# A change to a kernel

A Trainium2 kernel in Tile. Each change is traced through the code before it is run; then its result is given, and at the end why.

## The inputs

From the reference program:

~~~python
D_MODEL = 1024
BATCH = 1
SEQ = 256
DEPTH = 1
CHUNK = 64
HEAD_DIM = 64
FOX_HEADS = 8
HGRN_HEADS = 8
FOX_WIDTH = FOX_HEADS * HEAD_DIM
HGRN_WIDTH = HGRN_HEADS * HEAD_DIM
N_BRANCHES = 2
Q_BLOCK = 128
N_EXPERTS = 16
N_GROUPS = 4
EXPERTS_PER_GROUP = N_EXPERTS // N_GROUPS
TOP_K = 2
D_EXPERT = D_MODEL
MOE_BLOCK = 512
LN_EPS = 1e-5
RMS_EPS = 1e-6
MASK_VALUE = -1e30
ALPHA = (2 * DEPTH) ** 0.25
BETA = (8 * DEPTH) ** -0.25
IN_SIZES = (FOX_WIDTH, FOX_WIDTH, FOX_WIDTH, FOX_HEADS, HGRN_WIDTH, HGRN_WIDTH, HGRN_WIDTH, HGRN_WIDTH, N_BRANCHES * D_MODEL)
N_IN = sum(IN_SIZES)
VALUE_SLOTS = (2, 6)
FOX_F_SLOT = 3
kernel_name = 'hybrid_fox_hgrn2_grouped_moe_deepnorm'
_drawn_inputs = setup_inputs
def setup_inputs(seed: int = 0) -> dict:
    key = jax.random.key(seed)
    ks = jax.random.split(key, 24)
    nrm = jax.random.normal
    f32 = jnp.float32
    col_scale = jnp.concatenate([jnp.full((s,), BETA if i in VALUE_SLOTS else 1.0, f32) for i, s in enumerate(IN_SIZES)])
    fox_f_off = sum(IN_SIZES[:FOX_F_SLOT])
    b_in = 0.02 * nrm(ks[4], (DEPTH, N_IN), f32)
    b_in = b_in.at[:, fox_f_off:fox_f_off + FOX_HEADS].add(jnp.linspace(1.0, 4.0, FOX_HEADS))
    return {
        'x': nrm(ks[0], (BATCH, SEQ, D_MODEL), f32),
        'ln_in_g': 1.0 + 0.02 * nrm(ks[1], (D_MODEL,), f32),
        'ln_in_b': 0.02 * nrm(ks[2], (D_MODEL,), f32),
        'w_in': nrm(ks[3], (DEPTH, D_MODEL, N_IN), f32) * D_MODEL ** -0.5 * col_scale,
        'b_in': b_in,
        'w_fox_branch': nrm(ks[5], (DEPTH, FOX_WIDTH, D_MODEL), f32) * FOX_WIDTH ** -0.5 * BETA,
        'hgrn_lb_logits': 0.1 * nrm(ks[6], (DEPTH, HGRN_WIDTH), f32),
        'hgrn_norm_g': 1.0 + 0.02 * nrm(ks[7], (DEPTH, HGRN_WIDTH), f32),
        'w_hgrn_branch': nrm(ks[8], (DEPTH, HGRN_WIDTH, D_MODEL), f32) * HGRN_WIDTH ** -0.5 * BETA,
        'w_mix_out': nrm(ks[9], (DEPTH, D_MODEL, D_MODEL), f32) * D_MODEL ** -0.5 * BETA,
        'b_mix_out': 0.02 * nrm(ks[10], (DEPTH, D_MODEL), f32),
        'ln1_g': 1.0 + 0.02 * nrm(ks[11], (DEPTH, D_MODEL), f32),
        'ln1_b': 0.02 * nrm(ks[12], (DEPTH, D_MODEL), f32),
        'router_w': nrm(ks[13], (D_MODEL, N_EXPERTS), f32) * D_MODEL ** -0.5,
        'router_b': 0.01 * nrm(ks[14], (N_EXPERTS,), f32),
        'expert_w1': nrm(ks[15], (DEPTH, N_EXPERTS, D_MODEL, D_EXPERT), f32) * D_MODEL ** -0.5,
        'expert_w3': nrm(ks[16], (DEPTH, N_EXPERTS, D_MODEL, D_EXPERT), f32) * D_MODEL ** -0.5 * BETA,
        'expert_w2': nrm(ks[17], (DEPTH, N_EXPERTS, D_EXPERT, D_MODEL), f32) * D_EXPERT ** -0.5 * BETA,
        'ln2_g': 1.0 + 0.02 * nrm(ks[18], (DEPTH, D_MODEL), f32),
        'ln2_b': 0.02 * nrm(ks[19], (DEPTH, D_MODEL), f32),
    }
def setup_inputs(seed=0):
    import zlib
    import numpy as np
    out = dict(_drawn_inputs(seed))
    spreads = {}
    factors = {'hgrn_norm_g': 22.971,
     'ln2_g': 24.3,
     'ln2_b': 23.848,
     'b_mix_out': 2.724,
     'router_b': 2.692}
    for name, (base, spread) in spreads.items():
        noise = np.random.default_rng([zlib.crc32(name.encode()), seed]).standard_normal(out[name].shape)
        drawn = base * np.exp(spread * noise) if base else spread * noise
        out[name] = __import__('jax').numpy.asarray(drawn.astype(out[name].dtype))
    for name, factor in factors.items():
        out[name] = (out[name] * factor).astype(out[name].dtype)
    return out
~~~

## The kernel

This version passes the check below. Parts that the changes do not touch are left out, as marked.

~~~python
from contextlib import ExitStack
import numpy as np
import concourse.bass as bass
import concourse.tile as tile
from concourse import mybir
from concourse._compat import with_exitstack
F32 = mybir.dt.float32
F32R = mybir.dt.float32r
I32 = mybir.dt.int32
AF = mybir.ActivationFunctionType
OP = mybir.AluOpType
AX = mybir.AxisListType.X
ET = mybir.EngineType
PSUM = bass.MemoryType.PSUM
T, D, NE, S = 256, 1024, 16, 64
# ... lines 16 to 22 left out
for _name, _w in (("ing", 8), ("inb", 8), ("id", 128), ("bhf", 4), ("bhq", 4), ("bq", 4), ("bk", 4), ("bg", 16),
                  ("lb", 4), ("g1", 8), ("b1", 8), ("wff", 64), ("wr", 128), ("u", 256),
# ... lines 25 to 36 left out
def trunk(ctx: ExitStack, tc: tile.TileContext, x, cst_d, rows_d, wf, we, lvl_d, out):
    nc = tc.nc
    V, A, G, PE = nc.vector, nc.scalar, nc.gpsimd, nc.tensor
    def pool(name, bufs=1, **kw):
# ... lines 41 to 45 left out
    const = ctx.enter_context(tc.tile_pool(name="const", bufs=1))
    X = ctx.enter_context(tc.tile_pool(name="x", bufs=1))
    HI = ctx.enter_context(tc.tile_pool(name="hi", bufs=4))
    ring = ctx.enter_context(tc.tile_pool(name="ring", bufs=5))
    GP = tc.alloc_tile_pool(name="gp", bufs=1)
    P2 = tc.alloc_tile_pool(name="p2", bufs=1)
    P1 = tc.alloc_tile_pool(name="p1", bufs=4, side="right")
    PB = tc.alloc_tile_pool(name="pb", bufs=1, side="right")
    ps = ctx.enter_context(tc.tile_pool(name="ps", bufs=1, space=PSUM))
    ctx.enter_context(tc.manual_schedule(engines={ET.PE, ET.Activation, ET.DVE, ET.Pool}))
    def bank(tag, shape, name=None):
        return ps.tile(shape, F32, name=name or tag, tag=tag, bufs={"g": 4, "s": 2, "o": 2}[tag])
    xraw = X.tile([128, 2, D], F32, name="raw")
# ... lines 59 to 81 left out
    def C(name):
        a, b = _C[name]
        return cst[:, a:b]
# ... lines 85 to 87 left out
    ident, U, iota = C("id"), C("u"), C("io")
    tri = U[:, 0:128]
    ones_c = U[:, 128:256]
    eps_in = const.tile([128, 2], F32, name="eps")
    sm = const.tile([128, 96], F32, name="sm")
    hst = [P2.tile([128, 384], F32, name=f"hst{i}") for i in range(2)]
    V.memset(hst[0], 0.0)
    V.memset(eps_in[:, 0:1], LN_EPS)
    V.memset(eps_in[:, 1:2], RMS_EPS)
    G.memset(hst[1], 0.0)
    A.activation(sm[:, 90:91], eps_in[:, 0:1], AF.Exp)
    wp = bank("s", [128, 384])
    def warm(n, w):
        for _ in range(n):
            PE.matmul(wp[:, 0:w], hst[0][:, 0:128], hst[0][:, 0:w], start=True, stop=True)
    warm(11, 128)
    def mvs(tt):
        return sm[:, 48 + 2 * tt:50 + 2 * tt]
    def stats(tt, c, src, n=256):
        V.bn_stats(sm[:, 24 * tt + 6 * c:24 * tt + 6 * c + 6], src)
    def ln_scale(tt, n):
        mv = mvs(tt)
        V.bn_aggr(mv, sm[:, 24 * tt:24 * tt + 6 * n])
        A.activation(mv[:, 1:2], mv[:, 1:2], AF.Sqrt, bias=eps_in[:, 0:1])
        V.reciprocal(mv[:, 1:2], mv[:, 1:2])
        return mv
# ... lines 114 to 118 left out
    def prep(u):
# ... lines 120 to 122 left out
        hi = HI.tile([128, 512], F32R, name="hi", tag="hi")
        lo = HI.tile([128, 512], F32R, name="lo", tag="lo")
        if u in (28, 30):
            V.tensor_copy(hi, src)
        else:
            A.copy(hi, src)
        (G if on_pool(u) else V).tensor_sub(lo, src, hi.bitcast(F32))
        split[u] = hi, lo
# ... lines 131 to 133 left out
    def mm(u, tts=(0, 1)):
        i, c = u // 8, u % 8
        hi, lo = split[u]
        rh, rl = operands[i]()
        if KIND[i] == "tm":
            for tt in tts:
                if c == 0:
                    tmp[tt] = ([(bank("g", [128, 256]), 0), (bank("o", [128, 256]), 256)] if i == 14 and tt == 1
                               else [(bank("g", [128, 512]), 0)])
                t = slice(tt * 128, (tt + 1) * 128)
                for p, a in tmp[tt]:
                    b = a + 512 // len(tmp[tt])
                    PE.matmul(p, rh[:, c, t], hi[:, a:b], start=c == 0, stop=False, skip_group_check=True)
                    PE.matmul(p, rh[:, c, t], lo[:, a:b], start=False, stop=False, skip_group_check=True)
                    PE.matmul(p, rl[:, c, t], hi[:, a:b], start=False, stop=c == 7, skip_group_check=True)
                if c == 7:
                    done.append((i, tt, [p for p, _ in tmp[tt]]))
# ... lines 151 to 153 left out
        if k0 == 0:
            tmp["p"] = bank("g", [128, T])
        p = tmp["p"]
        for kk in range(4):
            k, w = k0 + kk, slice(kk * 128, (kk + 1) * 128)
            PE.matmul(p, hi[:, w], rh[:, k, :], start=k == 0, stop=False)
            PE.matmul(p, hi[:, w], rl[:, k, :], start=False, stop=False)
            PE.matmul(p, lo[:, w], rh[:, k, :], start=False, stop=k == nk - 1)
        if k0 + 4 == nk:
            done.append((i, c // 2 if nk == 8 else c, p))
# ... lines 164 to 168 left out
    def x_norm(tt, h):
        mv = mvs(tt)
        c = slice(h * 512, (h + 1) * 512)
        V.tensor_scalar(xraw[:, tt, c], xraw[:, tt, c], mv[:, 0:1], mv[:, 1:2], op0=OP.subtract, op1=OP.mult)
    xq = {}
    def x_turn(tt, j):
        p = bank("gggo"[j] if tt == 0 else "gsog"[j], [128, 2, 128])
        for i in range(2):
            k = 2 * j + i
            PE.transpose(p[:, i, :], xraw[:, tt, k * 128:(k + 1) * 128], ident)
        xq[tt, j] = p
    def x_affine(tt, j):
# ... lines 181 to 184 left out
        for i in range(2):
            k = slice(2 * j + i, 2 * j + i + 1)
            if j % 2 == 0:
                V.tensor_scalar(xt[:, i, :], p[:, i, :], C("ing")[:, k], C("inb")[:, k], op0=OP.mult, op1=OP.add)
            else:
                A.activation(xt[:, i, :], p[:, i, :], AF.Identity, bias=C("inb")[:, k], scale=C("ing")[:, k])
# ... lines 191 to 193 left out
    def x_lo(tt, j):
        at = slice(2 * j, 2 * j + 2), slice(tt * 128, (tt + 1) * 128)
        (G if j == 3 or (tt, j) == (1, 1) else V).tensor_sub(xl[:, at[0], at[1]], xq[tt, j], xh[:, at[0], at[1]].bitcast(F32))
# ... lines 197 to 202 left out
    ln_scale(0, 2)
# ... lines 204 to 220 left out
    V.bn_aggr(mvs(1), sm[:, 24:36])
# ... lines 222 to 224 left out
    A.activation(mvs(1)[:, 1:2], mvs(1)[:, 1:2], AF.Sqrt, bias=eps_in[:, 0:1])
    V.reciprocal(mvs(1)[:, 1:2], mvs(1)[:, 1:2])
# ... lines 227 to 258 left out
    resid = [lambda: (G.tensor_scalar(bA, bA, ALPHA, 0.0, op0=OP.mult, op1=OP.add),
                      G.tensor_scalar(gA, gA, ALPHA, 0.0, op0=OP.mult, op1=OP.add)),
             lambda: G.tensor_add(bA, bA, bM)]
    for tt in range(2):
        resid.append(lambda tt=tt: G.tensor_mul(xraw[:, tt, :], xraw[:, tt, :], gA))
        resid.append(lambda tt=tt: G.tensor_add(xraw[:, tt, :], xraw[:, tt, :], bA))
# ... lines 265 to 267 left out
    e0, e1 = lbt[:, 12:16], lbt[:, 16:20]
# ... lines 269 to 271 left out
    def small():
        V.tensor_tensor(e0, C("lb"), C("lb"), op=OP.subtract)
        A.activation(e0, e0, AF.Exp)
        V.reciprocal(e1, e0)
        V.tensor_mul(e0, e0, e1)
        V.tensor_tensor(lb, e0, e0, op=OP.subtract)
        V.tensor_scalar(omlb, lb, -1.0, 1.0, op0=OP.mult, op1=OP.add)
        V.tensor_scalar(nbhf, C("bhf"), -1.0, None, op0=OP.mult)
    def small2():
        wff3 = C("wff").rearrange("p (k c) -> p k c", c=8)
# ... lines 282 to 288 left out
    def p4(dt=F32, shape=(128, 4, T)):
        return P1.tile(list(shape), dt, name="p4", tag="p4")
# ... lines 291 to 297 left out
    late = {}
# ... lines 299 to 302 left out
    def ev_hf(b, p):
        A.activation(lf[:, b, :], p, AF.Sigmoid, bias=C("bhf")[:, b:b + 1])
        A.activation(hk[:, b, :], p, AF.Sigmoid, bias=nbhf[:, b:b + 1], scale=-1.0)
        V.tensor_scalar(lf[:, b, :], lf[:, b, :], omlb[:, b:b + 1], lb[:, b:b + 1], op0=OP.mult, op1=OP.add)
        V.tensor_scalar(hk[:, b, :], hk[:, b, :], omlb[:, b:b + 1], None, op0=OP.mult)
    def ev_hq(b, p):
        A.activation(hqt[:, b, :], p, AF.Sigmoid, bias=C("bhq")[:, b:b + 1])
        V.scalar_tensor_tensor(hqt[:, b, :], p, C("bhq")[:, b:b + 1], hqt[:, b, :], op0=OP.add, op1=OP.mult)
    def ev_hg(tt, p):
        if tt == 0:
            late["hgs"] = GP.tile([128, 2, 512], F32, name="hgs", tag="a")
        V.tensor_add(late["hgs"][:, tt, :], p[0], RB("bhg"))
    def hg_gate(tt):
        h = late["hgs"]
        s = P2.tile([128, 512], F32, name="sg", tag="st", bufs=4)
        A.activation(s, h[:, tt, :], AF.Sigmoid)
        G.tensor_mul(h[:, tt, :], h[:, tt, :], RB("ng"))
        G.tensor_mul(h[:, tt, :], h[:, tt, :], s)
    def ev_q(b, p):
        V.tensor_scalar(qT[:, b, :], p, C("bq")[:, b:b + 1], -0.125, op0=OP.add, op1=OP.mult)
    def ev_k(b, p):
        A.activation(kT[:, b, :], p, AF.Identity, bias=C("bk")[:, b:b + 1])
# ... lines 325 to 331 left out
    def hgrn_general(oh):
        lv = [P2.tile([128, 3, 128], F32, name="lv", tag="st", bufs=4) for _ in range(2)]
        for i in range(2):
            G.dma_start(lv[i], lvl_d[:, 3 * i:3 * i + 3, :])
        for j in range(4):
            B = P2.tile([128, T], F32, name="B", tag="b", bufs=2)
            V.tensor_tensor_scan(B, rst, lf[:, j, :], 0.0, OP.mult, OP.add)
# ... lines 339 to 341 left out
            def scores(q, k, put):
                for hh in range(2):
                    r = slice(64 * hh, 64 * hh + 64)
                    p = bank("s", [128, 256])
# ... lines 346 to 355 left out
            scores(hqt[:, j, :], hk[:, j, :], masked(ident))
            for i in range(6):
# ... lines 358 to 367 left out
                A.activation(k, k, AF.Exp, scale=-1.0)
# ... lines 369 to 385 left out
            V.tensor_scalar(q[:, 192:256], B[:, 192:256], Bc[:, 2, 63:64], None, op0=OP.add)
            V.tensor_copy(q[:, 128:192], B[:, 128:192])
            V.tensor_scalar(k[:, 0:64], dd[:, 0:64], Bc[:, 1, 63:64], None, op0=OP.add)
# ... lines 389 to 393 left out
            for hh in range(2):
                r = slice(64 * hh, 64 * hh + 64)
                st = sts[hh]
                p = bank("s", [128, 128])
# ... lines 398 to 409 left out
    def h_exps(j):
# ... lines 411 to 415 left out
        V.tensor_tensor_scan(B, rst, lf[:, j, :], 0.0, OP.mult, OP.add)
# ... lines 417 to 422 left out
        A.activation(kp, Dd, AF.Exp, scale=-1.0)
        V.tensor_add(ex[:, 0:2], r[:, 0:3:2], r[:, 1:4:2])
        V.scalar_tensor_tensor(ex[:, 2:6:3], r[:, 1:3], 2.0, r[:, 0:4:3], op0=OP.mult, op1=OP.add)
# ... lines 426 to 439 left out
    def h_scores(h):
# ... lines 441 to 443 left out
        p = bank("s", [128, 384])
# ... lines 445 to 455 left out
    def h_out(h):
        if h == 0:
            H["o"] = [bank("o", [128, 512]) for _ in range(2)]
# ... lines 459 to 465 left out
    def h_range2():
        H["pr"] = bank("g", [1, 128])
        PE.transpose(H["pr"], hrg[:, 32:33], ident)
# ... lines 469 to 475 left out
    def h_square(tt):
        H["q", tt] = sq = P2.tile([128, 512], F32, name="sq", tag="st", bufs=4)
        A.copy(sq, H["o"][tt])
        G.tensor_mul(sq, sq, sq)
    def h_sum(tt):
        V.tensor_reduce(rms[:, 8 * tt:8 * tt + 8], H["q", tt].rearrange("p (h d) -> p h d", d=64), AX, OP.add)
    def h_rms():
        A.activation(rms, rms, AF.Sqrt, bias=eps_in[:, 1:2], scale=1.0 / 64)
        V.reciprocal(rms, rms)
    def h_norm(tt):
# ... lines 486 to 488 left out
        G.tensor_mul(ot, ot, late["hgs"][:, tt, :])
    def feat_pe(ot):
        p = bank("g", [128, 4, 128])
        for j in range(4):
            PE.transpose(p[:, j, :], ot[:, j * 128:(j + 1) * 128], ident)
# ... lines 494 to 503 left out
    def f_proj():
        pf = bank("g", [16, T])
# ... lines 506 to 512 left out
    def f_turn():
        F["p"] = bank("g", [128, 2, 16])
        for tt in range(2):
            PE.transpose(F["p"][:, tt, :], F["ffs"][:, tt * 128:(tt + 1) * 128], ident[0:16, 0:16])
    def f_log():
        p = F["p"]
        f0 = f[:, 0, :].rearrange("p (a b) -> p a b", b=8)
        V.tensor_tensor(f0, p[:, :, 0:8], RB("bff")[:, None, :].to_broadcast([128, 2, 8]), op=OP.add)
        V.tensor_tensor(f0, f0, p[:, :, 8:16], op=OP.add)
# ... lines 522 to 530 left out
    def f_sum(j):
        pF = bank("g", [128, 2, 2, 128])
# ... lines 533 to 541 left out
    def f_mask(j):
        pF = F.pop(("F", j))
        nf = late["P3"].tile([128, 2, 3, 128], F32, name="nf", bufs=2)
        mk = C("mk")[:, None, :].to_broadcast([128, 2, 128])
        V.tensor_tensor(nf[:, :, 0, :], pF[:, :, 0, :], mk, op=OP.add)
        V.tensor_tensor(nf[:, :, 2, :], pF[:, :, 1, :], mk, op=OP.add)
        A.copy(nf[:, :, 1, :], pF[:, :, 0, :])
        F["n", j] = nf
    def f_scores(h):
        j, hh = h // 2, h % 2
        r = slice(64 * hh, 64 * hh + 64)
        p = bank("s", [128, 384])
# ... lines 554 to 556 left out
    def f_soft(h):
        p = F.pop(("s", h))
        nfh = F["n", h // 2][:, h % 2].rearrange("p b s -> p (b s)")
        L = late["P3"].tile([128, 384], F32, name="L", bufs=3)
        for tt, c in ((0, slice(0, 128)), (1, slice(128, 384))):
            i = slice(8 * tt + h, 8 * tt + h + 1)
            V.tensor_tensor_reduce(L[:, c], p[:, c], nfh[:, c], 1.0, 3e38, OP.add, OP.min, mn[:, i])
            A.activation(L[:, c], L[:, c], AF.Exp, bias=mn[:, i], scale=-1.0, accum_out=sums[:, i])
        F["L", h] = L
    def f_flip(h):
        L = F.pop(("L", h))
        pt = bank("s", [128, 384])
        for i in range(3):
            PE.transpose(pt[:, i * 128:(i + 1) * 128], L[:, i * 128:(i + 1) * 128], ident)
        F["t", h] = pt
    def f_probs(h):
        pts = late["P3"].tile([128, 384], F32, name="pts", bufs=2)
        A.copy(pts, F.pop(("t", h)))
        F["P", h] = pts
    def f_out(h):
        if h == 0:
            F["o"] = [bank("o", [128, 512]) for _ in range(2)]
        of, pts = F["o"], F.pop(("P", h))
# ... lines 580 to 583 left out
    def f_norm():
        V.reciprocal(rs, sums)
        for tt in range(2):
            ot = late["P3"].tile([128, 512], F32, name="ot", bufs=2)
# ... lines 588 to 591 left out
    def ev_gate(n):
        def ev(b, p):
            i = 4 * n + b
            A.activation(late["gates"][:, i, :], p, AF.Sigmoid if i >= NID else AF.Identity, bias=C("bg")[:, i:i + 1])
        return ev
    NID = 10
    def gate_bulk(a, b):
        g = late["gates"][:, a:b, :]
        A.activation(g, g, AF.Sigmoid)
    def ev_fox(b, p):
        V.tensor_mul(late["gates"][:, b, :], p, late["gates"][:, b, :])
    def ev_hgrn(b, p):
        g = late["gates"]
        V.tensor_mul(g[:, 8 + b, :], p, g[:, 8 + b, :])
        G.tensor_add(g[:, b, :], g[:, b, :], g[:, 8 + b, :])
    def mix_split(b):
        g, mh, ml = late["gates"][:, b:b + 2, :], late["mh"][:, b:b + 2, :], late["ml"][:, b:b + 2, :]
        A.copy(mh, g)
        V.tensor_sub(ml, g, mh.bitcast(F32))
    rT = {}
    def mix_add(half, tt, ps):
        for i, p in enumerate(ps):
            w = 512 // len(ps)
            c = slice(half * 512 + i * w, half * 512 + (i + 1) * w)
            V.tensor_add(xraw[:, tt, c], xraw[:, tt, c], p)
        for i in range(2):
            stats(tt, 2 * half + i, xraw[:, tt, half * 512 + i * 256:half * 512 + (i + 1) * 256])
    def mix_turn(half, tt, n=1):
        q = bank("s", [128, 4, 128])
        rT[tt] = HI.tile([128, 4, 128], F32, name="rT", tag="lo" if tt else "hi")
        for a in range(n):
            for i in range(4 // n * a, 4 // n * (a + 1)):
                k = 4 * half + i
                PE.transpose(q[:, i, :], xraw[:, tt, k * 128:(k + 1) * 128], ident)
        return q
    def mix_copy(tt, q, n=1):
        for a in range(n):
            c = slice(4 // n * a, 4 // n * (a + 1))
            A.copy(rT[tt][:, c, :], q[:, c, :])
    wg = const.tile([128, 8, 16], F32, name="wg")
    cb = const.tile([128, 16], F32, name="cb")
    cm = const.tile([128, 16], F32, name="cm")
    W = {}
    def w_scale():
        wr3 = C("wr").rearrange("p (k e) -> p k e", e=16)
        W["t"] = t = late["P3"].tile([128, 8, 16], F32, name="wt")
        W["s"] = s = late["P3"].tile([128, 2, 16], F32, name="ws")
        V.tensor_tensor(wg, wr3, C("g1")[:, :, None].to_broadcast([128, 8, 16]), op=OP.mult)
        V.tensor_tensor(t, wr3, C("b1")[:, :, None].to_broadcast([128, 8, 16]), op=OP.mult)
        for i, v in enumerate((wg, t)):
            V.tensor_reduce(s[:, i, :], v.rearrange("p k e -> p e k"), AX, OP.add)
    def w_sums():
        W["p"] = bank("g", [128, 32])
        PE.matmul(W["p"], ones_c, W["s"].rearrange("p i e -> p (i e)"), start=True, stop=True)
    def w_centre():
        p = W["p"].rearrange("p (i e) -> p i e", e=16)
        V.tensor_add(cb, p[:, 1, :], C("br"))
        V.tensor_scalar(cm, p[:, 0, :], 1.0 / D, None, op0=OP.mult)
        V.tensor_tensor(wg, wg, cm[:, None, :].to_broadcast([128, 8, 16]), op=OP.subtract)
    evac.update({0: ev_hv, 1: ev_hf, 2: ev_hq, 3: ev_hg, 4: ev_q, 5: ev_k, 6: ev_v, 11: ev_fox, 12: ev_hgrn,
                 13: lambda tt, p: mix_add(0, tt, p)})
    for n in range(4):
        evac[7 + n] = ev_gate(n)
    operands[11] = lambda: (oF["h"], oF["l"])
    operands[12] = lambda: (oH["h"], oH["l"])
    operands[13] = operands[14] = lambda: (late["mh"], late["ml"])
    exl = {}
    order = []
    for e in range(0, NE, 2):
        order += [(e, m) for m in range(4)] + [(e + 1, m) for m in range(4)]
        order += [(e, 4), (e + 1, 4), (e, 5), (e + 1, 5)] if e < LAST else [(e, 4), (e, 5), (e + 1, 4), (e + 1, 5)]
    nxt = [0]
    home = {}
    free = []
    def load_exp(pl, n=1):
        for _ in range(n):
            if nxt[0] >= len(order):
                free.append(pl)
# ... lines 670 to 687 stand in the diff
    at(post, 4, small2)
    at(post, 9, small3)
    at(post, 3, small)
    at(pe, 6, f_proj)
    at(post, 6, f_copy)
    at(pe, 7, f_turn)
    at(post, 8, f_log)
    for n, r in enumerate(resid):
        at(post, 4 + n, r)
    at(post, 12, h_ln, (0, 1, 2, 3))
    at(post, 12, f_log2)
    for h in range(8):
        at(pe, 17 + h, h_out, h)
        at(pe, max(16, 15 + h), h_scores, h)
        at(post, max(16, 15 + h), h_mask, h)
    for j in range(4):
        at(post, 13 + 2 * j, h_exps, j)
        at(post, 14 + 2 * j, h_mul, j)
    at(post, 20, h_range1)
    at(pe, 21, h_range2)
    at(post, 21, h_range3)
    at(post, 20, hg_gate, 0)
    at(post, 21, hg_gate, 1)
    at(post, 24, h_check)
    at(post, 24, h_square, 0)
    at(post, 25, h_square, 1)
    at(post, 25, h_sum, 0)
    at(post, 26, h_sum, 1)
    at(post, 26, h_rms)
    at(post, 27, h_norm, 0)
    at(post, 27, h_norm, 1)
    def h_feat_pe(tt):
        if tt == 0:
            oH["h"], oH["l"] = p4(F32R), p4(F32R)
        H["f", tt] = feat_pe(H["ot", tt])
    def h_feat(tt):
        feat_split(H["f", tt], oH, tt)
    for tt in range(2):
        at(pe if tt else mid, 28 + tt, h_feat_pe, tt)
        at(post, 29, h_feat, tt)
    def phase3():
        P2.release()
        GP.release()
        late["GA"] = ctx.enter_context(tc.tile_pool(name="ga", bufs=1))
# ... lines 732 to 738 stand in the diff
        at(post, 29 + 2 * j, f_mask, j)
    for h in range(8):
        at(pe, 32 + h, f_out, h)
    for h in range(8):
        at(pe, 31 + h, f_flip, h)
        at(post, 31 + h, f_probs, h)
    for h in range(8):
        at(pe, 30 + h, f_scores, h)
        at(post, 30 + h, f_soft, h)
    at(post, 39, f_norm)
    at(post, 39, gate_bulk, 0, 5)
    at(post, 40, gate_bulk, 5, NID)
    def o_feat_pe(tt):
        F["q", tt] = feat_pe(F["ot", tt])
    def o_feat(tt):
        feat_split(F["q", tt], oF, tt)
    for tt in range(2):
        at(pe, 40 + tt, o_feat_pe, tt)
        at(post, 40 + tt, o_feat, tt)
    def phase4():
        late["P3"].release()
        PB.release()
        late["E2"] = ctx.enter_context(tc.tile_pool(name="e2", bufs=2))
        load_exp(late["E2"], 2)
# ... lines 763 to 766 left out
    def mixed():
        mhl = X.tile([128, 2, 8, T], F32R, name="mhl", tag="w")
        late["mh"], late["ml"] = mhl[:, 0], mhl[:, 1]
# ... lines 770 to 772 left out
    def phase5():
        P1.release()
        late["RC"] = ctx.enter_context(tc.tile_pool(name="rc", bufs=1, side="right"))
        load_exp(late["RC"])
        load_exp(late["GA"])
    at(post, 53, phase5)
    at(post, 53, lambda: A.activation(sm[:, 90:91], eps_in[:, 0:1], AF.Sqrt))
# ... lines 780 to 782 left out
    def copy0(tt):
        mix_copy(tt, W["q"][tt])
    for tt in range(2):
        at(pe, 57, turn0, tt)
        at(post, 57, copy0, tt)
    def logits(half, tts=(0, 1)):
        for tt in tts:
            if half == 0:
                W["l", tt] = bank("g", [128, 16])
            for i in range(4):
                k = 4 * half + i
                PE.matmul(W["l", tt], rT[tt][:, i, :], wg[:, k, :], start=k == 0, stop=k == 7,
                          skip_group_check=True)
    at(mid, 58, logits, 0, (0,))
    at(pe, 59, logits, 0, (1,))
    for i in range(2, 60):
        for fn in pe.get(i, ()):
            fn()
        ready, done[:] = list(done), []
# ... lines 802 to 810 left out
        prep(2 * i + 4)
        for fn in mid.get(i, ()):
            fn()
        mm(2 * i + 1)
        if i % 4 == 3:
            if loaded[0] < 15:
                load_front(loaded[0])
                loaded[0] += 1
            else:
                load_exp(ring)
    raw = xraw
    pos = const.tile([128, 2, 16], F32, name="pos")
    gw = const.tile([128, 2, 16], F32, name="gw")
    sel = const.tile([128, 2, 16], F32, name="sel")
    lg = const.tile([128, 2, 16], F32, name="lg")
    t16 = const.tile([128, 5, 2, 16], F32, name="t16")
    t4 = const.tile([128, 2, 4], F32, name="t4")
    z = const.tile([128, 8, 2], F32, name="z")
    nmr = const.tile([128, 2], F32, name="nmr")
    cfl = const.tile([1, 1], I32, name="cfl")
    ga = const.tile([128, 16], F32, name="ga")
# ... lines 832 to 840 stand in the diff
        p = bank("g", [128, 128])
        for _ in range(n):
            PE.matmul(p, ident, ident, start=True, stop=True)
    mm(118, (0,))
# ... lines 845 to 873 stand in the diff
    GT = hiT[2][:, 256:512].rearrange("p (t s) -> p t s", t=2)
# ... lines 875 to 882 stand in the diff
        if half == 0:
            p = bank("g", [128, 4, 128])
            for i in range(4):
                k = 4 * nh + i
                PE.transpose(p[:, i, :], raw[:, tt, k * 128:(k + 1) * 128], ident)
            for i in range(4):
                k = 4 * nh + i
                A.activation(t[:, i, :], p[:, i, :], AF.Identity, bias=ga[:, 8 + k:9 + k], scale=ga[:, k:k + 1])
            return
        PE.matmul(acc[tt][nh], t[:, 0, :], zid, start=True, stop=False, skip_group_check=True)
        for i in range(1, 4):
            PE.matmul(acc[tt][nh][:, i * 128:(i + 1) * 128], t[:, i, :], ident, start=False, stop=False,
                      skip_group_check=True)
    d16 = C("desc")
    pm, w, s1, s2, n1 = [t16[:, i] for i in range(5)]
    def first(src, s, i):
        red(z[:, i], src)
        for tt in range(2):
            V.scalar_tensor_tensor(w[:, tt, :], src[:, tt, :], z[:, i, tt:tt + 1], d16, op0=OP.is_ge, op1=OP.mult)
        red(z[:, i + 1], w)
        if s is s1:
            V.tensor_tensor(n1, w, b2(z[:, i + 1], 16), op=OP.not_equal)
# ... lines 905 to 920 stand in the diff
    PE.matmul(pk[:, 1, :], tri, sel[:, 1, :], start=False, stop=True)
    V.tensor_tensor(pos, pk, sel, op=OP.mult)
    warm1(4)
    def gates():
        red(z[:, 0], lg)
        V.tensor_tensor(pm, lg, b2(z[:, 0], 16), op=OP.subtract)
        A.activation(pm, pm, AF.Exp)
        red(z[:, 1], pm, OP.add)
        V.reciprocal(z[:, 1], z[:, 1])
        V.tensor_tensor(pm, pm, b2(z[:, 1], 16), op=OP.mult)
        V.tensor_tensor(s1, s1, pm, op=OP.mult)
        V.tensor_tensor(s2, s2, pm, op=OP.mult)
        V.tensor_add(gw, s1, s2)
        red(z[:, 2], gw, OP.add)
        V.reciprocal(z[:, 2], z[:, 2])
        V.tensor_tensor(gw, gw, b2(z[:, 2], 16), op=OP.mult)
        pc = bank("g", [128, 16])
        PE.matmul(pc, ones_c, sel[:, 0, :], start=True, stop=False)
        PE.matmul(pc, ones_c, sel[:, 1, :], start=False, stop=True)
        V.tensor_reduce(sm[0:1, 60:61], pc[0:1, :], AX, OP.max)
        V.tensor_scalar(cfl, sm[0:1, 60:61], float(S), None, op0=OP.is_gt)
# ... lines 942 to 944 left out
    def gather(g):
        p = bank("g", [128, 4, 128])
        for i in range(4):
            k = 4 * g + i
            for tt in range(2):
                PE.matmul(p[:, i, :], raw[:, tt, k * 128:(k + 1) * 128], oneh2[:, tt, :], start=tt == 0, stop=tt == 1)
        return p
    def gather_put(g, p):
        t = xg[g]
        if g == 0:
            bc = lambda n: C(n)[:, 0:4, None].to_broadcast([128, 4, 128])
            V.tensor_tensor(t, p, bc("g1"), op=OP.mult)
            V.tensor_tensor(t, t, bc("b1"), op=OP.add)
        else:
            for i in range(4):
                A.activation(t[:, i, :], p[:, i, :], AF.Identity, bias=C("b1")[:, 4 + i:5 + i],
                             scale=C("g1")[:, 4 + i:5 + i])
    def gate_lists(e):
        V.tensor_tensor(oneh, oneh, gw[:, :, e:e + 2][:, :, :, None].to_broadcast([128, 2, 2, S]), op=OP.mult)
    def turn_lists():
        p = bank("g", [128, 2, 128])
        for tt in range(2):
            PE.transpose(p[:, tt, :], oneh2[:, tt, :], ident)
        A.copy(GT, p)
    def up(e, m, halves=(0, 1), h=None):
        h = h or bank("g", [128, 512])
        for kh in halves:
# ... lines 972 to 978 stand in the diff
        p = bank("g", [128, 4, 128])
        for i in range(4):
            PE.transpose(p[:, i, :], sg[:, i * 128:(i + 1) * 128], ident)
        return p
    def down(e):
        py = [bank("g", [128, 512]) for _ in range(2)]
        for f in range(8):
            c0 = (f % 4) * 128 + (f // 4) * 64
            for nh in range(2):
                for a in range(2):
                    wt = exl[e + a, 4 + f // 4][f % 4]
                    PE.matmul(py[nh][64 * a:64 * a + 64, :], hT[a][:, c0:c0 + 64], wt[:, nh * 512:nh * 512 + 512],
                              start=f == 0, stop=f == 7)
            if f % 4 == 3:
                for a in range(2):
                    load_exp(home[e + a, 4 + f // 4])
        A.copy(y[0], py[0])
        V.tensor_copy(y[1], py[1])
    def combine():
        for tt in range(2):
            for nh in range(2):
                PE.matmul(acc[tt][nh], GT[:, tt, :], y[nh], start=False, stop=False, skip_group_check=True)
    def turn_lists2():
        p = [bank("g", [128, 2, 128]) for _ in range(2)]
        for a in range(2):
            for tt in range(2):
                for r in (slice(0, 64), slice(64, 128)):
                    PE.matmul(p[a][r, tt, :], oneh[:, tt, a, :], ident, start=True, stop=True)
        for a in range(2):
            A.copy(GT2[a], p[a])
    def down2(e, nh, parts):
        a = e % 2
        if parts[0] == 0:
            W["y"] = bank("g", [128, 512])
        py = W["y"]
        for f in range(2 * parts[0], 2 * parts[-1] + 2):
            c0 = (f % 4) * 128 + (f // 4) * 64
            r = slice(64 * (f % 2), 64 * (f % 2) + 64)
            PE.matmul(py[r, :], hT[a][:, c0:c0 + 64], exl[e, 4 + nh][f // 2][:, f % 2 * 512:f % 2 * 512 + 512],
                      start=f < 2, stop=f >= 6)
        if parts[-1] == 3:
            load_exp(home[e, 4 + nh])
            A.copy(y[nh], py)
    def combine2(e, nh, stop):
        for tt in range(2):
            PE.matmul(acc[tt][nh], GT2[e % 2][:, tt, :], y[nh], start=False, stop=stop, skip_group_check=True)
    par = {}
    def norm_params():
        pl = next(p for p in free if p is not late["E1"])
        a = pl.tile([128, 4096], F32, name="par", tag="w")
        homes = [ring] * 5 + [late["E2"]] * 2 + [late["GA"], late["RC"], X]
        for p in (pl, home[NE - 1, 4], home[NE - 1, 5]):
# ... lines 1031 to 1033 left out
        for i, n in enumerate(("g2", "b2")):
            for hf in range(2):
                p = bank("g", [128, 512])
                for k in range(4):
                    c = 4 * hf + k
                    PE.matmul(p[:, k * 128:(k + 1) * 128], C(n)[:, c:c + 1].to_broadcast([128, 128]), ident,
# ... lines 1040 to 1043 left out
    def more_slots():
# ... lines 1045 to 1047 left out
        sh = sm[:, 64:66]
        for e in range(NE):
            for m in range(6):
                G.dma_start(wt[m], we[e, m])
            for b in range(2):
                for tt in range(2):
                    V.tensor_scalar(sh[:, tt:tt + 1], pos[:, tt, e:e + 1], -float(S + 128 * b), None, op0=OP.add)
                    V.tensor_scalar(t2[:, tt, :], iota, sh[:, tt:tt + 1], None, op0=OP.is_equal)
                for kk in range(2):
                    p = bank("g", [128, 4, 128])
                    for i in range(4):
                        k = 4 * kk + i
                        for tt in range(2):
                            PE.matmul(p[:, i, :], raw[:, tt, k * 128:(k + 1) * 128], t2[:, tt, :],
                                      start=tt == 0, stop=tt == 1)
                    for i in range(4):
                        k = 4 * kk + i
                        V.tensor_scalar(t1[:, k, :], p[:, i, :], C("g1")[:, k:k + 1], C("b1")[:, k:k + 1],
                                        op0=OP.mult, op1=OP.add)
                pg = bank("g", [128, 2, 128])
                for tt in range(2):
                    V.tensor_scalar(t2[:, tt, :], t2[:, tt, :], gw[:, tt, e:e + 1], None, op0=OP.mult)
                    PE.transpose(pg[:, tt, :], t2[:, tt, :], ident)
                V.tensor_copy(t2[:, 2:4, :], pg)
                for fh in range(2):
                    h = {}
                    for m in (0, 2):
                        h[m] = bank("g", [128, 512])
                        for k in range(8):
                            c = (k % 4) * 1024 + fh * 512
                            PE.matmul(h[m], t1[:, k, :], wt[m + k // 4][:, c:c + 512], start=k == 0, stop=k == 7)
                    A.activation(sgm, h[0], AF.Sigmoid)
                    V.tensor_mul(hh, h[0], sgm)
                    V.tensor_mul(hh, hh, h[2])
                    pt = bank("g", [128, 4, 128])
                    for i in range(4):
                        PE.transpose(pt[:, i, :], hh[:, i * 128:(i + 1) * 128], ident)
                    V.tensor_copy(t3[:, 4 * fh:4 * fh + 4, :], pt)
                for nh in range(2):
                    py = bank("g", [128, 512])
                    for f in range(8):
                        i, c = (4 + f // 4, (f % 4) * 1024 + nh * 512) if e < LAST else (4 + nh, f * 512)
                        PE.matmul(py, t3[:, f, :], wt[i][:, c:c + 512], start=f == 0, stop=f == 7)
                    V.tensor_copy(yb, py)
# ... lines 1092 to 1120 stand in the diff
        if e == 0:
            residual(1, 0, 1)
            residual(1, 1, 0)
        up(e + 1, 0, (1,), h)
        A.activation(sg, h, AF.Sigmoid)
        V.tensor_mul(sg, sg, h)
        if e == 0:
            residual(1, 1, 1)
        h = up(e + 1, 2)
        V.tensor_mul(sg, sg, h)
        if e < LAST:
            find(e + 2)
            p = gather(0)
            gather_put(0, p)
        else:
            down2(e, 0, (0, 1, 2, 3))
        pt = turn_pe()
        A.copy(hT[1], pt.rearrange("p a b -> p (a b)"))
        if e < LAST:
            p = gather(1)
            gather_put(1, p)
# ... lines 1142 to 1150 left out
    A.activation(sm[:, 90:91], eps_in[:, 0:1], AF.Sqrt)
# ... lines 1152 to 1156 left out
    for tt in range(2):
# ... lines 1158 to 1160 left out
    for tt in range(2):
        mv = mvs(tt)
        stats(tt, 1, acc[tt][1])
        V.bn_aggr(mv, sm[:, 24 * tt:24 * tt + 12])
        A.activation(mv[:, 1:2], mv[:, 1:2], AF.Sqrt, bias=eps_in[:, 0:1])
    for tt in range(2):
        mv, o = mvs(tt), par["out"][:, tt, :]
        V.reciprocal(mv[:, 1:2], mv[:, 1:2])
        V.tensor_scalar(nmr[:, tt:tt + 1], mv[:, 0:1], mv[:, 1:2], -1.0, op0=OP.mult, op1=OP.mult)
        for nh in range(2):
            m = 1024 - (512, 192)[tt] if nh else 512
            if nh:
                c = slice(m, 1024)
                A.activation(o[:, c], acc[tt][1][:, m - 512:512], AF.Identity, bias=nmr[:, tt:tt + 1], scale=mv[:, 1:2])
                G.tensor_mul(o[:, c], o[:, c], par["g2"][:, c])
                G.tensor_add(o[:, c], o[:, c], par["b2"][:, c])
            c = slice(nh * 512, m)
            if m > nh * 512:
                V.scalar_tensor_tensor(o[:, c], acc[tt][nh][:, 0:m - nh * 512], mv[:, 0:1], par["g2"][:, c],
                                       op0=OP.subtract, op1=OP.mult)
                V.scalar_tensor_tensor(o[:, c], o[:, c], mv[:, 1:2], par["b2"][:, c], op0=OP.mult, op1=OP.add)
            c = slice(nh * 512, nh * 512 + 512)
# ... lines 1183 to 1190 left out
def layout(i):
# ... lines 1192 to 1194 left out
    fq, fk, fv, ff, hq, hf, hi, hg, gt = [slice(o[n], o[n + 1]) for n in range(9)]
    t = np.arange(128)
    tri = (t[:, None] <= t[None, :]).astype(np.float32)
    cst = {
        "ing": _cols(i["ln_in_g"]), "inb": _cols(i["ln_in_b"]), "bhf": _cols(b[hf]), "bhq": _cols(b[hq]),
        "bq": _cols(b[fq]), "bk": _cols(b[fk]), "bg": _cols(b[gt]), "lb": _cols(i["hgrn_lb_logits"][0]),
        "g1": _cols(i["ln1_g"][0]), "b1": _cols(i["ln1_b"][0]), "g2": _cols(i["ln2_g"][0]),
# ... lines 1202 to 1210 left out
    rows = {"bhi": b[hi], "bhg": b[hg], "ng": i["hgrn_norm_g"][0], "bv": b[fv], "bff": b[ff],
# ... lines 1212 to 1215 left out
    fr = [_tm(w[:, hi]), _fm(w[:, hf]), _fm(w[:, hq]), _tm(w[:, hg]), _fm(w[:, fq]), _fm(w[:, fk]), _tm(w[:, fv])]
# ... lines 1217 to 1219 left out
    we = np.stack([i["expert_w1"][0], i["expert_w3"][0], i["expert_w2"][0]], 1)
    w2 = we[LAST:, 2].reshape(NE - LAST, 8, 128, 2, 512).transpose(0, 3, 2, 1, 4).reshape(NE - LAST, 2, 128, 4096)
    we = we.reshape(NE, 3, 2, 4, 128, D).transpose(0, 1, 2, 4, 3, 5).reshape(NE, 6, 128, 4096)
    we = np.ascontiguousarray(we)
    we[LAST:, 4:6] = w2
    s, tt = t[:, None], t[None, :]
    lvl = np.stack([((s ^ tt) >= m) & ((s ^ tt) < 2 * m) & (s < tt) for m in (1, 2, 4, 8, 16, 32)], 1)
    return {
        "x": np.ascontiguousarray(i["x"][0]), "cst": np.ascontiguousarray(pack), "rows": rows,
        "wf": wf, "we": we, "lvl": lvl.astype(np.float32),
    }
def kernel(**inputs):
# ... lines 1232 to 1235 left out
    for name, a in layout(inputs).items():
        arrays[f"in_{name}_dram"] = a
        args.append(nc.dram_tensor(f"in_{name}_dram", a.shape, mybir.dt.from_np(a.dtype), kind="ExternalInput").ap())
    args.append(nc.dram_tensor("out_0_dram", (T, D), F32, kind="ExternalOutput").ap())
# ... lines 1240 to 1243 left out
~~~

## The check

Each version is built for the chip and then run in the instruction-level simulator with its race detector on. The run must end, and the outputs must be finite and agree with the reference within bounds. A version can fail by a data race, a semaphore race, a deadlock, NaN or inf, wrong values, a read of memory that it has not written, or a refusal by the build. The simulator fills memory that was never written with NaN and refuses most reads of bytes that still belong to an earlier tile. Tile gives a tile its slot at its first write; tiles of one tag take their slots in the order in which the code first writes them, while other ready work may be reordered; a deadlock over slots is found when the kernel is built.

## Change 1, to the kernel above

~~~diff
--- before.py
+++ after.py
@@ -670,18 +670,27 @@
                 return
             e, m = order[nxt[0]]
             home[e, m] = pl
-            parts = 4 if pl is late["E1"] or nxt[0] >= len(order) - 5 else 1
             if pl is late["E1"]:
-                exl[e, m] = [pl.tile([128, 1024], F32, name="w", tag="w") for _ in range(4)]
+                load_e1(e, m)
+                load_e1(e, m)
             else:
                 t = pl.tile([128, 4096], F32, name="w", tag="w")
                 exl[e, m] = [t[:, i * 1024:(i + 1) * 1024] for i in range(4)]
-            if parts == 4:
-                for i in range(4):
-                    nc.sync.dma_start(exl[e, m][i], we[e, m, :, i * 1024:(i + 1) * 1024])
-            else:
-                nc.sync.dma_start(t, we[e, m])
+                if nxt[0] >= len(order) - 5:
+                    for i in range(4):
+                        nc.sync.dma_start(exl[e, m][i], we[e, m, :, i * 1024:(i + 1) * 1024])
+                else:
+                    nc.sync.dma_start(t, we[e, m])
             nxt[0] += 1
+    def load_e1(e, m):
+        ts = exl.setdefault((e, m), [])
+        for _ in range(2):
+            t = late["E1"].tile([128, 1024], F32, name="w", tag="w")
+            nc.sync.dma_start(t, we[e, m, :, len(ts) * 1024:(len(ts) + 1) * 1024])
+            ts.append(t)
+    def wcol(e, m, k, nh):
+        t = exl[e, m][k]
+        return t[nh] if isinstance(t, list) else t[:, nh * 512:nh * 512 + 512]
     pe, mid, post = {}, {}, {}
     def at(d, i, fn, *a):
         d.setdefault(i, []).append(lambda: fn(*a))
@@ -732,7 +741,9 @@
         late["E1"] = ctx.enter_context(tc.tile_pool(name="e1", bufs=4))
         late["P3"] = tc.alloc_tile_pool(name="p3", bufs=1)
         late["gates"] = late["GA"].tile([128, 16, T], F32, name="gates", tag="w")
-        load_exp(late["E1"])
+        exl[0, 0] = [None, None]
+        load_e1(0, 0)
+        nxt[0] += 1
     at(pe, 29, phase3)
     for j in range(4):
         at(pe, 29 + 2 * j, f_sum, j)
@@ -832,9 +843,7 @@
     V.tensor_scalar(ga[:, 0:8], C("g1"), ALPHA, None, op0=OP.mult)
     V.tensor_scalar(ga[:, 8:16], C("b1"), ALPHA, None, op0=OP.mult)
     def norm1(tt):
-        mv = mvs(tt)
-        V.tensor_scalar(nmr[:, tt:tt + 1], mv[:, 0:1], mv[:, 1:2], -1.0, op0=OP.mult, op1=OP.mult)
-        A.activation(raw[:, tt, :], raw[:, tt, :], AF.Identity, bias=nmr[:, tt:tt + 1], scale=mv[:, 1:2])
+        A.activation(raw[:, tt, :], raw[:, tt, :], AF.Identity, bias=nmr[:, tt:tt + 1], scale=mvs(tt)[:, 1:2])
     def logit(tt):
         V.scalar_tensor_tensor(lg[:, tt, :], W["l", tt], mvs(tt)[:, 1:2], cb, op0=OP.mult, op1=OP.add)
     def warm1(n):
@@ -845,29 +854,42 @@
     mm(119, (0,))
     mm(118, (1,))
     mm(119, (1,))
+    hiT = [HI.tile([128, 512], F32, name=f"e{i}", tag="hi") for i in range(4)]
+    loT = [HI.tile([128, 512], F32, name=f"f{i}", tag="lo") for i in range(4)]
     load_exp(ring)
     load_exp(X)
+    for i in range(2):
+        exl[0, 0][i] = loT[2 * i:2 * i + 2]
+        for nh in range(2):
+            nc.sync.dma_start(loT[2 * i + nh], we[0, 0, :, i * 1024 + nh * 512:i * 1024 + nh * 512 + 512])
+    SPLIT = nxt[0]
+    home[order[SPLIT]] = late["E1"]
+    load_e1(*order[SPLIT])
+    nxt[0] += 1
     p0, p1 = [p for _, _, p in done]
     mix_add(1, 0, p0)
+    mix_add(1, 1, p1)
+    for tt in range(2):
+        V.bn_aggr(mvs(tt), sm[:, 24 * tt:24 * tt + 24])
     q0 = mix_turn(1, 0)
     mix_copy(0, q0)
-    warm1(6)
-    ln_scale(0, 4)
-    mix_add(1, 1, p1)
+    warm1(4)
     q1 = mix_turn(1, 1)
-    mix_copy(1, q1, 2)
-    logits(1, (0,))
-    ln_scale(1, 4)
-    logits(1, (1,))
-    warm1(8)
-    logit(0)
-    logit(1)
+    for tt in range(2):
+        A.activation(mvs(tt)[:, 1:2], mvs(tt)[:, 1:2], AF.Sqrt, bias=eps_in[:, 0:1])
+        if tt == 0:
+            mix_copy(1, q1, 2)
+        logits(1, (tt,))
+        V.reciprocal(mvs(tt)[:, 1:2], mvs(tt)[:, 1:2])
+        V.tensor_scalar(nmr[:, tt:tt + 1], mvs(tt)[:, 0:1], mvs(tt)[:, 1:2], -1.0, op0=OP.mult, op1=OP.mult)
+    for tt in range(2):
+        logit(tt)
+        norm1(tt)
+    warm1(14)
     def b2(t, n):
         return t[:, :, None].to_broadcast([128, 2, n])
     def red(dst, src, op=OP.max):
         V.tensor_reduce(dst, src, AX, op)
-    hiT = [HI.tile([128, 512], F32, name=f"e{i}", tag="hi") for i in range(4)]
-    loT = [HI.tile([128, 512], F32, name=f"f{i}", tag="lo") for i in range(4)]
     xg = [t.rearrange("p (k s) -> p k s", s=128) for t in hiT[0:2]]
     oneh = hiT[2][:, 0:256].rearrange("p (t a s) -> p t a s", t=2, a=2)
     oneh2 = hiT[2][:, 0:256].rearrange("p (t s) -> p t s", t=2)
@@ -875,8 +897,6 @@
     GT2 = oneh2, GT
     sg, hT, y = hiT[3], loT[0:2], loT[2:4]
     zid = hT[1]
-    G.memset(zid[:, 128:512], 0.0)
-    G.tensor_scalar(zid[:, 0:128], ident, 1.0, 0.0, op0=OP.mult, op1=OP.add)
     acc = [[bank("s" if tt else "o", [128, 512], f"acc{tt}{nh}") for nh in range(2)] for tt in range(2)]
     def residual(tt, nh, half):
         t = y[nh].rearrange("p (k s) -> p k s", s=128)
@@ -905,16 +925,12 @@
         V.tensor_tensor(s, w, b2(z[:, i + 1], 16), op=OP.is_equal)
     q4 = lambda t: t.rearrange("p a (g e) -> p (a g) e", e=4)
     first(lg, s1, 0)
-    norm1(0)
-    norm1(1)
     red(t4.rearrange("p a g -> p (a g)"), q4(n1), OP.min)
     V.scalar_tensor_tensor(q4(pm), t4.rearrange("p a g -> p (a g)")[:, :, None].to_broadcast([128, 8, 4]), -NEG,
                            q4(lg), op0=OP.mult, op1=OP.add)
     V.scalar_tensor_tensor(pm, s1, -2 * NEG, pm, op0=OP.mult, op1=OP.add)
     first(pm, s2, 2)
     V.tensor_add(sel, s1, s2)
-    residual(0, 0, 0)
-    warm1(3)
     pk = bank("g", [128, 2, 16])
     PE.matmul(pk[:, 0, :], tri, sel[:, 0, :], start=True, stop=True)
     PE.matmul(pk[:, 1, :], ones_c, sel[:, 0, :], start=True, stop=False)
@@ -972,7 +988,7 @@
             for k in range(4):
                 for nh in range(2):
                     PE.matmul(h[64 * nh:64 * nh + 64, :], xg[kh][:, k, 64 * (e % 2):64 * (e % 2) + 64],
-                              exl[e, m + kh][k][:, nh * 512:nh * 512 + 512], start=kh + k == 0, stop=kh == 1 and k == 3)
+                              wcol(e, m + kh, k, nh), start=kh + k == 0, stop=kh == 1 and k == 3)
             load_exp(home[e, m + kh])
         return h
     def turn_pe():
@@ -1092,29 +1108,57 @@
                     for tt in range(2):
                         PE.matmul(acc[tt][nh], t2[:, 2 + tt, :], yb, start=False, stop=True, skip_group_check=True)
     find(0)
-    gp = [gather(0)]
-    gather_put(0, gp[0])
-    gp.append(gather(1))
-    gather_put(1, gp[1])
+    def gather2(j):
+        p = bank("g", [128, 2, 128])
+        for i in range(2):
+            k = 2 * j + i
+            for tt in range(2):
+                PE.matmul(p[:, i, :], raw[:, tt, k * 128:(k + 1) * 128], oneh2[:, tt, :], start=tt == 0, stop=tt == 1)
+        for i in range(2):
+            k = 2 * j + i
+            t = xg[j // 2][:, k % 4, :]
+            if j % 2 == 0:
+                A.activation(t, p[:, i, :], AF.Identity, bias=C("b1")[:, k:k + 1], scale=C("g1")[:, k:k + 1])
+            else:
+                V.tensor_scalar(t, p[:, i, :], C("g1")[:, k:k + 1], C("b1")[:, k:k + 1], op0=OP.mult, op1=OP.add)
+    def up0(h, k):
+        for nh in range(2):
+            PE.matmul(h[64 * nh:64 * nh + 64, :], xg[k // 4][:, k % 4, 0:64], wcol(0, k // 4, k % 4, nh),
+                      start=k == 0, stop=False)
+        if k == 3:
+            load_e1(*order[SPLIT])
+    gather2(0)
+    gather2(1)
+    h0 = bank("g", [128, 512])
+    up0(h0, 0)
+    up0(h0, 1)
+    gather2(2)
+    gather2(3)
+    up0(h0, 2)
+    up0(h0, 3)
+    G.memset(zid[:, 128:512], 0.0)
+    G.tensor_scalar(zid[:, 0:128], ident, 1.0, 0.0, op0=OP.mult, op1=OP.add)
     gates()
     for e in range(0, NE, 2):
-        h = up(e, 0)
+        h = up(e, 0) if e else up(0, 0, (1,), h0)
         A.activation(sg, h, AF.Sigmoid)
         V.tensor_mul(sg, sg, h)
         if e:
             combine()
         gate_lists(e)
         if e == 0:
-            residual(0, 0, 1)
-            residual(0, 1, 0)
+            residual(0, 0, 0)
         h = up(e, 2)
         V.tensor_mul(sg, sg, h)
         if e == 0:
-            residual(0, 1, 1)
-            residual(1, 0, 0)
+            residual(0, 0, 1)
+            residual(0, 1, 0)
         if e == LAST:
             norm_params()
         (turn_lists if e < LAST else turn_lists2)()
+        if e == 0:
+            residual(0, 1, 1)
+            residual(1, 0, 0)
         h = up(e + 1, 0, (0,))
         p = turn_pe()
         A.copy(hT[0], p.rearrange("p a b -> p (a b)"))
~~~

### Trace

1. The hunks in order:
 - `load_exp`: the `E1` branch becomes two `load_e1` calls. `load_e1` adds two [128,1024] `E1` tiles at a time. `wcol` picks a weight slice from either a tile or a list of two tiles.
 - `phase3`: `exl[0,0] = [None, None]`, then one `load_e1(0, 0)`, `nxt` to 1.
 - `norm1`: the `nmr` write moves out.
 - After `mm(119,(1,))`: the `hiT`/`loT` tiles (pool `HI`, tags "hi" and "lo") move up. Four DMAs write `loT[0..3]`, and half of `order[SPLIT]` is loaded to `E1`. The stats, turns, logits and norms are reordered.
 - The `zid` writes on Pool and the first `residual` move later.
 - `up` reads through `wcol`.
 - `gather2`, `up0` and `h0` (tag "g") replace the first gathers and half of `up(0,0)`; the residual calls shift.

2. `E1` slots, with bufs=4. `phase3` starts with a list of length 2, so `load_e1(0,0)` reads columns 2·1024 and 3·1024 and appends indices 2 and 3, using two slots. At `SPLIT`, `load_e1(*order[SPLIT])` starts from an empty list and takes the other two. `up0(h0, 3)` calls `load_e1` again after the k=2 and k=3 matmuls are issued, so it waits only for readers already ahead of it. Is any of the four entries missing later? After two calls the list has indices 0 to 3. `home[0,0]` is never set, but the only call that would read it, `up(0,0)` with kh=0, is replaced by `up0`, and `up(0, 0, (1,), h0)` asks for `home[0, 1]`. That closes.

3. `wcol` for (0,0): `exl[0,0][0] = loT[0:2]` and `[1] = loT[2:4]` are lists, so `t[nh]` gives a [128,512] tile. The DMA for i=1, nh=1 writes `loT[3]` from columns 1536 to 2047, which is k=1, nh=1. Entries 2 and 3 are tiles sliced by `nh * 512`. Shapes and order agree with the old slices.

4. `up0` accumulation: k=0 has `start=True` for rows 0-63 and for rows 64-127. The Trainium skill's PSUM page says a first matmul clears bits per bank and per 32-partition quadrant written, so the two halves are independent. `up(0,0,(1,),h0)` evaluates `kh + k == 0` as false throughout and stops at k=3. The K sum is 0 to 7 once each. `h0` is one of four "g" tiles; `gather2(2)`, `gather2(3)` and `pc` take others, and its readers come before `residual(0,0,0)` asks for another bank. No fault here.

5. The "lo" tag. Pool: `HI = ctx.enter_context(tc.tile_pool(name="hi", bufs=4))`. None of the printed `HI.tile` calls passes its own `bufs`, so "lo" has four slots. The question is who needs one at the same time. Users near the changed code, in the order of their first writes:
 - `prep` tiles for units up to 119, last read by `mm(119, (1,))`;
 - `rT[1]` of half 0, written by `copy0(1)`, last read by `logits(0, (1,))`;
 - `loT[0]`, `loT[1]`, `loT[2]`, `loT[3]`, now first written by `nc.sync.dma_start(loT[2 * i + nh], ...)`;
 - `rT[1]` of half 1: `rT[tt] = HI.tile([128, 4, 128], F32, name="rT", tag="lo" if tt else "hi")`, first written by `mix_copy(1, q1, 2)`.

6. Slots by hand. The half-0 `rT[1]` and the prep tiles end with matmuls issued before these DMAs or just ahead of them, so all four slots come free. The four DMAs take them: `loT[0]` to `loT[3]` fill 4 of 4. The half-1 `rT[1]` is the fifth and must wait until some `loT` tile is released.

7. When is a `loT` tile released? After all its accessors. `hT, y = loT[0:2], loT[2:4]`. `hT[0]` is written by `A.copy(hT[0], ...)` in every expert pair and read by `down`/`down2`. `hT[1]` also serves as `zid` and is read likewise. `y[0]` and `y[1]` are written in `down`/`down2` and read by `combine`/`combine2`. Their earliest readers, the `up0` matmuls, already come after the routing. So all four stay live to the last experts.

8. Can those accessors run before the half-1 `rT[1]` copy? `mix_copy(1, q1, 2)` is on Activation. `logits(1, (1,))` on PE reads `rT[1]`, and `logit(1)` feeds `lg`, then `first`, `sel`, `pos`, `find(0)`, the gathers, `up0`, and everything after. These follow by data, not just by queue position. The copies into `hT` on the ACT queue also stand behind the waiting copy; the schedule for PE, Activation, DVE and Pool is manual. So `rT[1]` waits for `loT` to be released, and `loT` waits for work that needs `rT[1]`: a cycle.

9. Could the order be turned, `rT[1]` first? The DMAs come from `nc.sync`, outside the manual engines, so they might be delayed as work. But tiles of one tag are first written in code order, and the `loT` DMAs stand before `mix_turn(1, 1)` and its copy. Before the change the `loT` tiles were first written only after the logits, when `rT[1]` could be released; now the DMAs pull those first writes ahead. Nothing breaks the cycle.

10. The "hi" tag by the same test: `hiT` tiles move up only as `tile()` calls. Their first writes come later: `oneh` in `hiT[2]` from `find(0)`, `xg` from `gather2`, `sg` in the loop. The half-0-bank `rT[0]` of half 1 is written before them and last read by `logits(1, (0,))`. Four slots then suffice.

11. Remaining places. `V.bn_aggr(mvs(tt), sm[:, 24 * tt:24 * tt + 24])` follows both `mix_add(1, ...)` and covers four 6-wide groups. `nmr` is written on VectorE before `norm1` reads it, and `logit(tt)` reads the reciprocal. `raw` is overwritten by `norm1` after the transposes of `mix_turn`, and Tile orders that. `gather2` reads PSUM on ACT and VectorE, which is legal. `zid` is now written after `up0` has read the weights in `loT[1]`, a write after a read that Tile orders. `residual` with half 0 writes `y`, also after `up0`.

12. Weighing: the index, accumulation and load-order suspicions close. The shortage of "lo" slots does not. Five live tiles meet four slots, the fifth is needed to reach the release of any of the other four, and this holds on every schedule. It should be found when the kernel is built, as a deadlock over slots, ahead of any run.

Verdict before the run: it deadlocks (chance of passing: 3 in 100).

### Result

The version deadlocked.

~~~text
DeadlockException: Deadlock detected!
Tile w_3544 (needed by I-3545, InstDMACopy from kernel.py::689) is waiting for a slot of tag 'w' (without tag= or offset=, a tile's tag is its name) of pool 'e1' (bufs=4); all of that tag's slots are held by w_2096, w_2098, w_3411, w_3413.
Tile rT_3437 (needed by I-3443, InstTensorCopy from kernel.py::630) is waiting for a slot of tag 'lo' of pool 'hi' (bufs=4); all of that tag's slots are held by f0_3399, f1_3400, f2_3401, f3_3402.
Tile w_3575 (needed by I-3576, InstDMACopy from kernel.py::683) is waiting for a slot of tag 'w' (without tag= or offset=, a tile's tag is its name) of pool 'e2' (bufs=2); all of that tag's slots are held by w_2796, w_2798.
Tile w_3608 (needed by I-3609, InstDMACopy from kernel.py::683) is waiting for a slot of tag 'w' (without tag= or offset=, a tile's tag is its name) of pool 'ring' (bufs=5); all of that tag's slots are held by w_2853, w_2999, w_3155, w_3256, w_3403.
Tile w_3696 (needed by I-3697, InstDMACopy from kernel.py::683) is waiting for a slot of tag 'w' (without tag= or offset=, a tile's tag is its name) of pool 'rc' (bufs=1); all of that tag's slots are held by w_3201.
Tile w_3706 (needed by I-3707, InstDMACopy from kernel.py::683) is waiting for a slot of tag 'w' (without tag= or offset=, a tile's tag is its name) of pool 'ga' (bufs=1); all of that tag's slots are held by w_3203.
Tile w_3778 (needed by I-3779, InstDMACopy from kernel.py::683) is waiting for a slot of tag 'w' (without tag= or offset=, a tile's tag is its name) of pool 'x' (bufs=1); all of that tag's slots are held by w_3405.
If the tiles on a line above must be live at the same time, raise bufs= for their tag or give some of them another tag.
  line 1284, in kernel: with tile.TileContext(nc) as tc:
~~~

## Trying a fix

Steps 5 to 9 found this fault. `rT_3437` is the half-1 `rT[1]` first written at line 630; `f0_3399` to `f3_3402` are `loT`, holding all four "lo" slots of pool `hi`. The `e1` line, `w_3544`, and the other `w` lines are loads behind that cycle. The half-1 tile needs another tag.

~~~diff
--- before.py
+++ after.py
@@ -619,5 +619,5 @@
     def mix_turn(half, tt, n=1):
         q = bank("s", [128, 4, 128])
-        rT[tt] = HI.tile([128, 4, 128], F32, name="rT", tag="lo" if tt else "hi")
+        rT[tt] = HI.tile([128, 4, 128], F32, name="rT", tag="lo" if tt and half == 0 else "hi")
         for a in range(n):
             for i in range(4 // n * a, 4 // n * (a + 1)):
~~~

In half 1 both `rT` tiles now take "hi" slots once the last prep tiles are read. Both are released after `logits(1, ...)`, ahead of the first writes of `hiT`, so four slots serve and the early `loT` loads stay. The size is the same, 2 KiB per partition, and no space is added. The remaining risk is a second fault in the new `E1` halves, `h0` or the left-out lines; the printed index and bank counts close, so passing is likely. Chance of passing: 88 in 100.

The patched version passed the check.

The patched version passed: the build found no deadlock, and the values agree; it was not run on a chip. The patch cures the fault. It keeps the early `loT` loads and drops no part of the change; the half-1 `rT[1]` now shares the "hi" slots with `rT[0]`. By the rule on first writes, issuing the four DMAs after `mix_copy(1, q1, 2)` should also break the cycle, but would take back their early issue; this was not run.

## Why change 1 failed

The deciding rule stands under "The check": Tile gives a slot at the first write, and tiles of one tag are first written in code order. In the kernel before the change, the first write to any `loT` tile was `G.memset(zid[:, 128:512], 0.0)`, after the logits, so the half-1 `rT[1]` could take a "lo" slot and leave it first.

On a chip. The build stops while the instructions are being ordered, so no program exists and nothing reaches a chip.

The trace in hindsight. The trace's forecast was right. Steps 6 to 9 decided it, and the result settles the doubt of step 9, whether the copy could go ahead of the DMAs: it could not. One detail of step 5 is likely false, without effect on the verdict: its list puts all `prep` tiles before the half-0 `rT[1]`, but `copy0(1)` is registered in `post` at 57 and `prep(2 * i + 4)` at i = 57 prepares unit 118; where `post` runs is in left-out lines. Step 10 placed the first write of `oneh` in `find(0)`, whose definition is also left out. The findings of steps 4, 10 and 11 could not be run in the failing version, whose build stopped; the patched version kept those lines and passed, with one more `rT` in "hi" than step 10 counted.

To carry over. When a prefetch moves the first write of long-lived tiles ahead of a short-lived tile of the same tag, count the slots at the new place. If the long-lived tiles fill them all, check whether at least one can be released without the short-lived one; if none can, the build deadlocks.
